# A change to a kernel

A Trainium2 kernel in Tile. Each change is traced through the code before it is run; then its result is given, and at the end why.

## The inputs

From the reference program:

~~~python
D_MODEL = 1024
BATCH = 1
SEQ = 512
DEPTH = 1
D_MIX = D_MODEL
HEAD_DIM = 64
SB_HEADS = 8
SB_WIDTH = SB_HEADS * HEAD_DIM
SG_HEADS = 8
SG_WIDTH = SG_HEADS * HEAD_DIM
D_IN = 3 * SB_WIDTH + 2 * SG_WIDTH
CHUNK = 128
Q_BLOCK = 128
N_GROUPS = 4
EXPERTS_PER_GROUP = 8
TOP_K = 2
D_EXPERT = 512
EPS = 1e-6
kernel_name = "hymba_style_stickbreak_sgmlp_hiermoe"
_drawn_inputs = setup_inputs
def setup_inputs(seed: int = 0) -> dict:
    key = jax.random.key(seed)
    ks = jax.random.split(key, 20)
    f32 = jnp.float32
    nrm = lambda k, shape, s: jax.random.normal(k, shape, f32) * s
    gain = lambda k, shape: 1.0 + 0.02 * jax.random.normal(k, shape, f32)
    L, G, E = DEPTH, N_GROUPS, EXPERTS_PER_GROUP
    return {
        "x": jax.random.normal(ks[0], (BATCH, SEQ, D_MODEL), f32),
        "attn_norm_g": gain(ks[1], (L, D_MODEL)),
        "w_in": nrm(ks[2], (L, D_MODEL, D_IN), D_MODEL ** -0.5),
        "sg_norm_g": gain(ks[3], (L, SG_WIDTH)),
        "w_spatial": nrm(ks[4], (L, SG_HEADS, CHUNK, CHUNK), CHUNK ** -0.5),
        "b_spatial": gain(ks[5], (L, SG_HEADS, CHUNK)),
        "sb_out_norm_g": gain(ks[6], (L, SB_WIDTH)),
        "sg_out_norm_g": gain(ks[7], (L, SG_WIDTH)),
        "w_out": nrm(ks[8], (L, D_MIX, D_MODEL), D_MIX ** -0.5),
        "ffn_norm_g": gain(ks[9], (L, D_MODEL)),
        "w_router_group": nrm(ks[10], (L, D_MODEL, G), D_MODEL ** -0.5),
        "b_router_group": nrm(ks[11], (L, G), 0.01),
        "w_router_expert": nrm(ks[12], (L, G, D_MODEL, E), D_MODEL ** -0.5),
        "b_router_expert": nrm(ks[13], (L, G, E), 0.01),
        "w_gate": nrm(ks[14], (L, G, E, D_MODEL, D_EXPERT), D_MODEL ** -0.5),
        "w_up": nrm(ks[15], (L, G, E, D_MODEL, D_EXPERT), D_MODEL ** -0.5),
        "w_down": nrm(ks[16], (L, G, E, D_EXPERT, D_MODEL), D_EXPERT ** -0.5),
        "final_norm_g": gain(ks[17], (D_MODEL,)),
    }
def setup_inputs(seed=0):
    import zlib
    import numpy as np
    out = dict(_drawn_inputs(seed))
    spreads = {}
    factors = {'sg_norm_g': 5.018,
     'b_spatial': 3.899,
     'sb_out_norm_g': 3.166,
     'sg_out_norm_g': 4.167,
     'ffn_norm_g': 3.012,
     'b_router_group': 4.4,
     'b_router_expert': 4.963,
     'final_norm_g': 2.876}
    for name, (base, spread) in spreads.items():
        noise = np.random.default_rng([zlib.crc32(name.encode()), seed]).standard_normal(out[name].shape)
        drawn = base * np.exp(spread * noise) if base else spread * noise
        out[name] = __import__('jax').numpy.asarray(drawn.astype(out[name].dtype))
    for name, factor in factors.items():
        out[name] = (out[name] * factor).astype(out[name].dtype)
    return out
~~~

## The kernel

This version passes the check below. Parts that the changes do not touch are left out, as marked.

~~~python
from contextlib import ExitStack
import concourse.bass as bass
import concourse.tile as tile
from concourse import mybir
from concourse.masks import make_identity
from concourse._compat import with_exitstack
F32 = mybir.dt.float32
F32R = mybir.dt.float32r
BF = mybir.dt.bfloat16
I32 = mybir.dt.int32
AF = mybir.ActivationFunctionType
OP = mybir.AluOpType
AX = mybir.AxisListType
ET = mybir.EngineType
PS = bass.MemoryType.PSUM
DR = bass.MemoryType.DRAM
P = 128
T = 512
NCH = 4
D = 1024
KD = 8
NH = 8
E = 32
F = 512
EPS = 1e-6
BIG = 1.0e30
SLOTS = 96
SL0 = 48
SL2 = 64
SL1 = SLOTS - SL0
R0 = SLOTS - SL2
PAD = 4096.0
NRB = 2
NP = 2
E0 = 0
GUU = (0, 1)
NRC = 0
NSB = 8
NYB = 3
CB = 1
EV = (0, 1)
SPL = (0, 0, 1, 1, 2, 3, 4, 5, 5, 6, 7, 8, 9, 9, 9, 9, 9, 9)
POOLP = ((0, 2), (0, 2), (0,))
@with_exitstack
def layer_kernel(ctx, tc, xr, xT, gT, w_inT, w_inR, sgg, wsT, bsp, sbg, sog, w_out, ffp, ffg, wr, br,
# ... lines 46 to 48 left out
    def bcast(ap2d, cols):
        return bass.AP(tensor=ap2d.tensor, offset=ap2d.offset, ap=[[0, P], [1, cols]])
    per = ctx.enter_context(tc.tile_pool(name="per", bufs=1))
    split = ctx.enter_context(tc.tile_pool(name="split", bufs=NSB))
    splits = [split] * NSB
    ringa = ctx.enter_context(tc.tile_pool(name="ringa", bufs=2))
    dram = ctx.enter_context(tc.tile_pool(name="dram", bufs=1, space=DR))
    h = per.tile([P, NCH, D], F32, name="h")
    xn_d = dram.tile([T, D], F32, name="xn_d")
    def raw_tile(name, pool=None):
        return (pool or ringa).tile([P, 4096], F32, tag="raw", name=name)
    def next_split():
        splits.append(splits.pop(0))
        return splits[-1]
    def more_splits(n, name, at):
        pool = ctx.enter_context(tc.tile_pool(name=name, bufs=n, side="right"))
        splits[at:at] = [pool] * n
    def split_piece(src, name, pool=False):
        hi, lo = (next_split().tile(list(src.shape), F32R, tag="hi", name=f"{i}_{name}") for i in ("hi", "lo"))
        nc.scalar.copy(hi, src)
        if pool:
            nc.gpsimd.tensor_tensor(lo, src, hi.bitcast(F32), op=OP.subtract)
        else:
            nc.vector.tensor_tensor(lo, src, hi.bitcast(F32), op=OP.subtract)
        return hi, lo
    def mm3(ps, l, r, first, last):
        (lh, ll), (rh, rl) = l, r
        nc.tensor.matmul(ps, lh, rh, start=first, stop=False)
        nc.tensor.matmul(ps, lh, rl, start=False, stop=False)
        nc.tensor.matmul(ps, ll, rh, start=False, stop=last)
    fea_s, feb_s, xtp = ExitStack(), ExitStack(), ExitStack()
    fea = fea_s.enter_context(tc.tile_pool(name="fea", bufs=1))
    fec = fea_s.enter_context(tc.tile_pool(name="fec", bufs=1))
    feb = feb_s.enter_context(tc.tile_pool(name="feb", bufs=1))
    xt = xtp.enter_context(tc.tile_pool(name="xtp", bufs=1, side="right")).tile([P, KD, T], F32, name="xt")
    gTs = per.tile([P, KD], F32, name="gTs")
    wqk = [raw_tile("wqk0").rearrange("p (b k c) -> p b k c", b=4, k=KD), None, None]
    wrow = [None, None]
    def load_wT(t_, i):
        dma(wqk[t_][:, i], w_inT[:, t_ * 4 + i])
    load_wT(0, 0)
    dma(gTs, gT)
# ... lines 91 to 96 left out
    def load_wR(i):
        wrow[i] = raw_tile(f"wr{i}").rearrange("p (k c) -> p k c", k=KD)
        for k in range(0, KD, 2):
            dma(wrow[i][:, k:k + 2], w_inR[:, i, k:k + 2])
    load_wR(0)
    load_wT(0, 2)
    load_wT(0, 3)
    nc.scalar.preload_act_table_set("natural_log_exp_and_others")
    identf = per.tile([P, P], F32, name="identf")
    make_identity(nc, identf)
    jp = feb.tile([P, P], I32, name="jp")
    nc.gpsimd.iota(jp, pattern=[[1, P]], base=0, channel_multiplier=-1)
    mhalf = per.tile([P, NCH], F32, name="mhalf")
    nc.gpsimd.memset(mhalf, -0.5)
    slotf = per.tile([P, P], F32, name="slotf")
    nc.gpsimd.iota(slotf, pattern=[[1, P]], base=0, channel_multiplier=0, allow_small_or_imprecise_dtypes=True)
    second = per.tile([P, 1], F32, name="second")
    sec = feb.tile([P, P], F32, name="sec")
    nc.gpsimd.iota(sec, pattern=[[1, SL2], [0, 2]], base=R0, channel_multiplier=0,
                   allow_small_or_imprecise_dtypes=True)
    nc.vector.scalar_tensor_tensor(sec, sec, 1.0, identf, op0=OP.mult, op1=OP.mult, accum_out=second)
    tlocf = per.tile([P, 1], F32, name="tlocf")
    nc.gpsimd.iota(tlocf, pattern=[[0, 1]], base=0, channel_multiplier=1, allow_small_or_imprecise_dtypes=True)
    nc.vector.tensor_tensor(second, second, tlocf, op=OP.subtract)
    codes = per.tile([P, NCH], F32, name="codes")
    nc.gpsimd.iota(codes, pattern=[[1, NCH]], base=-32, channel_multiplier=0, allow_small_or_imprecise_dtypes=True)
    tokc = per.tile([P, NCH], F32, name="tokc")
    nc.gpsimd.iota(tokc, pattern=[[P, NCH]], base=-int(PAD), channel_multiplier=1, allow_small_or_imprecise_dtypes=True)
    desc = per.tile([P, 32], F32, name="desc")
    nc.gpsimd.iota(desc, pattern=[[-1, 32]], base=32, channel_multiplier=0, allow_small_or_imprecise_dtypes=True)
    def rsqrt(dst, ms, n, add=EPS):
        nc.vector.tensor_scalar(ms, ms, add, None, op0=OP.add)
        nc.gpsimd.tensor_tensor(dst, ms, mhalf[:, :n], op=OP.pow)
    xhi = fea.tile([P, KD, T], F32R, tag="mh", name="xhi")
    xlo = fea.tile([P, KD, T], F32R, tag="ml", name="xlo")
    def split_T(t_, i):
        return split_piece(wqk[t_][:, i], f"w{t_}_{i}")
    wq0 = split_T(0, 0)
    for k in range(KD):
        nc.scalar.activation(xhi[:, k], xt[:, k], AF.Copy, scale=gTs[:, k:k + 1])
        nc.vector.scalar_tensor_tensor(xlo[:, k], xt[:, k], gTs[:, k:k + 1], xhi[:, k].bitcast(F32),
                                       op0=OP.mult, op1=OP.subtract)
    wk0 = split_T(0, 1)
    identb = feb.tile([P, P], BF, name="identb")
    nc.vector.tensor_copy(identb, identf)
    ucum = feb.tile([P, P], F32R, name="ucum")
    nc.vector.tensor_scalar(ucum, jp, 0.0, -1.0, op0=OP.is_le, op1=OP.mult)
    mones = feb.tile([P, P], F32R, name="mones")
    nc.vector.tensor_scalar(mones, jp, 0.0, -1.0, op0=OP.mult, op1=OP.add)
    cmask = feb.tile([P, P], BF, name="cmask")
    nc.vector.tensor_scalar(cmask, jp, 0.0, -BIG, op0=OP.is_le, op1=OP.mult)
    sggs = per.tile([P, NCH], F32, name="sggs")
    sbgs = per.tile([P, NCH], F32, name="sbgs")
    sogs = per.tile([P, NCH], F32, name="sogs")
    for t_, s_ in ((sggs, sgg), (sbgs, sbg), (sogs, sog)):
        dma(t_, s_)
    ms1 = per.tile([P, NCH], F32, name="ms1")
    rs1 = per.tile([P, NCH], F32, name="rs1")
    vgn = feb.tile([P, NCH, 512], F32, name="vgn")
    uT = feb.tile([P, NCH, T], F32, name="uT")
    sbT = feb.tile([P, NCH, T], F32, name="sbT")
    rsB = feb.tile([P, T], F32, name="rsB")
    xtp.close()
    att, attp, zps = ExitStack(), ExitStack(), ExitStack()
    ap_ = att.enter_context(tc.tile_pool(name="ap", bufs=1, side="right"))
    mp = attp.enter_context(tc.tile_pool(name="mp", bufs=2, space=PS))
    zp = zps.enter_context(tc.tile_pool(name="zp", bufs=2, space=PS))
    vr = ap_.tile([P, NCH, 512], F32, name="vr")
    def proj_T(t_, i, w=None, ps=None):
        w, wl = w or split_T(t_, i)
        if ps is None:
            ps = mp.tile([P, T], F32, tag="mm", name=f"pT{t_}_{i}")
        for k in range(KD):
            mm3(ps, (w[:, k], wl[:, k]), (xhi[:, k], xlo[:, k]), k == 0, k == KD - 1)
        return ps
    def proj_R(i, evac):
        pieces = [split_piece(wrow[i][:, 2 * j:2 * j + 2], f"w{i}_{j}") for j in range(4)]
        for c in range(NCH):
            ps = mp.tile([P, 512], F32, tag="mm", name=f"pR{i}_{c}")
            ts_ = slice(c * P, (c + 1) * P)
            for k in range(KD):
                hi, lo = pieces[k // 2]
                mm3(ps, (xhi[:, k, ts_], xlo[:, k, ts_]), (hi[:, k % 2], lo[:, k % 2]), k == 0, k == KD - 1)
            evac(c, ps)
    OFF = {0: 0, 1: 512, 3: 896, 2: 1024}
    ZW = 1280
    st, QK = {}, {}
    def evac_qk(hp, nm, ps, scale):
        t = ap_.tile([P, T], F32, tag=nm, name=f"{nm}{hp}")
        nc.vector.scalar_tensor_tensor(t, ps, scale, rsB, op0=OP.mult, op1=OP.mult)
        hi = ap_.tile([P, T], F32R, tag=nm + "h", name=f"{nm}h{hp}")
        lo = ap_.tile([P, T], F32R, tag=nm + "l", name=f"{nm}l{hp}")
        nc.scalar.copy(hi, t)
        nc.vector.tensor_tensor(lo, t, hi.bitcast(F32), op=OP.subtract)
        QK[hp, nm] = (hi, lo)
    def proj_qk(hp):
        i = 2 * (hp % 2)
        evac_qk(hp, "q", proj_T(hp // 2, i), 0.125)
        evac_qk(hp, "k", proj_T(hp // 2, i + 1), 1.0)
    def proj_qk0():
        zq = zp.tile([P, 3, T], F32, tag="z", name="zq")
# ... lines 198 to 211 left out
    def att_qk(hd):
        hp, r0 = hd // 2, (hd % 2) * 64
        z = zp.tile([P, 1536], F32, tag="z", name=f"z{hd}")
# ... lines 215 to 223 left out
        t = ap_.tile([P, ZW], F32, tag="t", bufs=2, name=f"t{hd}")
        hi = ap_.tile([P, ZW], F32R, tag="shi", bufs=2, name=f"shi{hd}")
        lo = ap_.tile([P, ZW], F32R, tag="slo", name=f"slo{hd}")
        zz = z[:, :ZW]
        nc.scalar.activation(t, zz, AF.Abs)
        nc.scalar.activation(t, t, AF.Exp, scale=-1.0)
# ... lines 230 to 232 left out
        nc.vector.tensor_tensor(lo, t, hi.bitcast(F32), op=OP.subtract)
        st[hd] = (z, t, hi, lo)
    def att_cum(hd):
        z, t, hi, lo = st[hd]
        for c in range(NCH):
            o = OFF[c]
            for cc in range(c, NCH):
                oo, ww = OFF[cc], T - cc * P
                lhs = ucum if cc == c else mones
                dst = z[:, o + (cc - c) * P:o + (cc - c) * P + ww]
                nc.tensor.matmul(dst, lhs, hi[:, oo:oo + ww], start=False, stop=False, skip_group_check=True)
                nc.tensor.matmul(dst, lhs, lo[:, oo:oo + ww], start=False, stop=cc == NCH - 1,
                                 skip_group_check=True)
        nc.scalar.activation(t, z[:, :ZW], AF.Exp)
    def att_av(hp):
        for c in range(NCH):
            o, w = OFF[c], T - c * P
            for r in range(2):
                hd = 2 * hp + r
                z, t = st[hd][:2]
                nc.tensor.matmul(z[r * 64:r * 64 + 64, c * P:512], vr[:, c, hd * 64:(hd + 1) * 64], t[:, o:o + w],
                                 start=c == 0, stop=c == NCH - 1, skip_group_check=True)
        for r in range(2):
            nc.vector.tensor_copy(sbT[r * 64:r * 64 + 64, hp], st[2 * hp + r][0][r * 64:r * 64 + 64, :512])
    sqs, rsb = {}, {}
    def branch_sq(b, src, hp):
        if hp == 0:
            sqs[b] = feb.tile([P, T], F32, name=f"sq{b}")
            nc.scalar.activation(sqs[b], src[:, hp], AF.Square)
        else:
            t = feb.tile([P, T], F32, tag="sqt", bufs=2, name=f"sqt{b}_{hp}")
            nc.scalar.activation(t, src[:, hp], AF.Square)
            nc.gpsimd.tensor_tensor(sqs[b], sqs[b], t, op=OP.add)
    def branch_split(b, src, g, hp):
        nc.scalar.activation(mh[:, b * 4 + hp], src[:, hp], AF.Copy, scale=g[:, hp:hp + 1])
        nc.vector.scalar_tensor_tensor(ml[:, b * 4 + hp], src[:, hp], g[:, hp:hp + 1],
                                       mh[:, b * 4 + hp].bitcast(F32), op0=OP.mult, op1=OP.subtract)
    def branch_scale(b):
        pm = mp.tile([P, T], F32, tag="mm", name=f"pm{b}")
        for c in range(NCH):
            nc.tensor.matmul(pm[:, c:c + 1], sqs[b][:, c * P:(c + 1) * P], meanc, start=True, stop=True,
                             skip_group_check=True)
        msb = per.tile([P, NCH], F32, name=f"msb{b}")
        nc.vector.tensor_copy(msb, pm[:, :NCH])
        rsb[b] = per.tile([P, NCH], F32, name=f"rb{b}")
        rsqrt(rsb[b], msb, NCH)
    meanc = per.tile([P, 1], F32, name="meanc")
    nc.vector.memset(meanc, 1.0 / 512.0)
    wst = feb.tile([P, NH, P], F32, name="wst")
    bB = feb.tile([P, NCH, P], F32, name="bB")
# ... lines 283 to 298 left out
    ringb = ctx.enter_context(tc.tile_pool(name="ringb", bufs=NRB, side="right"))
    more_splits(4, "split2", len(splits))
    keep = ctx.enter_context(tc.tile_pool(name="keep", bufs=1, side="right"))
# ... lines 302 to 305 left out
    tril = feb.tile([P, P], F32, name="tril")
# ... lines 307 to 312 left out
    W = {}
    nraw = [0]
    def load_w(e, i):
        t_ = raw_tile(f"r{e}_{i}", rings[nraw[0] % len(rings)])
        nraw[0] += 1
        n = 4 if (e, i) == (E - 1, 2) else NP if e >= E0 else 1
        for j in range(n):
            js = slice(j * 4096 // n, (j + 1) * 4096 // n)
            dma(t_[:, js], (w_gate, w_up, w_down)[i][e][:, js])
        W.setdefault(e, [None] * 3)[i] = t_
    order = [(0, 0), (0, 1)] + [x for e in range(1, E - 1) for x in ((e, 0), (e - 1, 2), (e, 1))]
    order += [(E - 1, 0), (E - 1, 1), (E - 2, 2), (E - 1, 2)]
    nload = [0]
    def load_next(n=1):
        for x in order[nload[0]:nload[0] + n]:
            load_w(*x)
        nload[0] += n
    rings = [ringb] * NRB + [ringa] * 2
    load_next(NRB)
    wrs = fec.tile([P, KD, 36], F32, name="wrs")
    dma(wrs, wr)
    ffgs = fec.tile([P, KD], F32, name="ffgs")
    dma(ffgs, ffg)
    brB = fec.tile([P, 36], F32, name="brB")
    dma(brB, bcast(br, 36))
    msv = per.tile([P, NCH], F32, name="msv")
    rsv = per.tile([P, NCH], F32, name="rsv")
    def ev_vg(c, ps):
        nc.scalar.activation(vgn[:, c], ps, AF.Gelu_apprx_tanh, scale=rs1[:, c:c + 1])
        sq_ = feb.tile([P, T], F32, tag="sqt", bufs=2, name=f"sqv{c}")
        nc.scalar.activation(sq_, vgn[:, c], AF.Square, scale=512.0 ** -0.5, accum_out=msv[:, c:c + 1])
        rsqrt(rsv[:, c:c + 1], msv[:, c:c + 1], 1)
        nc.vector.tensor_scalar(vgn[:, c], vgn[:, c], rsv[:, c:c + 1], None, op0=OP.mult)
    proj_R(1, ev_vg)
    for hp in range(NCH):
        nc.vector.tensor_tensor(uT[:, hp], proj_T(2, hp), rsB, op=OP.mult)
        nc.scalar.activation(uT[:, hp], uT[:, hp], AF.Gelu_apprx_tanh)
    nc.scalar.preload_act_table_set("natural_log_exp_and_others")
    wo = [None, None]
    for b in (0, 1):
# ... lines 353 to 355 left out
    mh = fea.tile([P, KD, T], F32R, tag="mh", name="mhi")
    ml = fea.tile([P, KD, T], F32R, tag="ml", name="mlo")
    zps.close()
    wp = ExitStack()
    op_ = wp.enter_context(tc.tile_pool(name="op", bufs=3, space=PS))
    tp = wp.enter_context(tc.tile_pool(name="tp", bufs=1, space=PS))
    rp = wp.enter_context(tc.tile_pool(name="rp", bufs=1, space=PS))
    PW = {}
    def split_wo(b, n, i):
        src = wo[b][:, 2 * i:2 * i + 2, n * 512:(n + 1) * 512]
        PW.setdefault((b, n), []).append(split_piece(src, f"o{b}_{n}_{i}"))
    def wo_mm(ps, b, n, c, *ks):
        ts_ = slice(c * P, (c + 1) * P)
        for k in ks:
            hi, lo = PW[b, n][k // 2]
            mm3(ps, (mh[:, b * 4 + k, ts_], ml[:, b * 4 + k, ts_]), (hi[:, k % 2], lo[:, k % 2]), k == 0, k == 3)
    def wo_add(ps, b, n, c):
        cs = slice(n * 512, (n + 1) * 512)
        nc.vector.scalar_tensor_tensor(h[:, c, cs], ps, rsb[b][:, c:c + 1], h[:, c, cs], op0=OP.mult, op1=OP.add)
    def mix(hp):
        mx = mp.tile([P, T], F32, tag="mm", name=f"mx{hp}")
        for c in range(NCH):
            for r in range(2):
                hd = 2 * hp + r
                nc.tensor.matmul(mx[r * 64:(r + 1) * 64, c * P:(c + 1) * P], vgn[:, c, hd * 64:(hd + 1) * 64],
                                 wst[:, hd], start=True, stop=True, skip_group_check=True)
        tmp = feb.tile([P, T], F32, tag="sqt", bufs=2, name=f"tm{hp}")
        nc.vector.scalar_tensor_tensor(tmp.rearrange("p (c t) -> p c t", c=NCH), mx.rearrange("p (c t) -> p c t", c=NCH),
                                       sggs[:, hp:hp + 1], bB[:, hp, None, :].to_broadcast([P, NCH, P]),
                                       op0=OP.mult, op1=OP.add)
        nc.vector.tensor_tensor(uT[:, hp], uT[:, hp], tmp, op=OP.mult)
    XS, PC, GU, HS, YS, SG, SEL = {}, {}, {}, {}, {}, {}, {}
    def split_w(e, i, *pcs, pool=None):
        for pc in pcs:
            src = W[e][i][:, pc * 1024:(pc + 1) * 1024].rearrange("p (a c) -> p a c", a=2)
            PC[e, i, pc] = split_piece(src, f"e{e}_{i}_{pc}", pc in (POOLP[i] if pool is None else pool))
    early_splits = [(split_wo, 0, 1, 1), (split_wo, 1, 0, 0), (split_wo, 1, 0, 1), (split_wo, 1, 1, 0),
                    (split_wo, 1, 1, 1)]
    early_splits += [(split_w, 0, 0, pc) for pc in range(4)]
    def ahead(u):
        for f_ in early_splits[SPL[u]:SPL[u + 1]]:
            f_[0](*f_[1:])
            if f_ in ((split_wo, 0, 1, 1), (split_w, 0, 0, 0), (split_w, 0, 0, 3)):
                load_next()
    for n, i in ((0, 0), (0, 1), (1, 0)):
        split_wo(0, n, i)
# ... lines 402 to 412 left out
    for u in range(8):
        n, c = divmod(u, 4)
        ps = op_.tile([P, 512], F32, tag="o", name=f"o0_{n}_{c}")
# ... lines 416 to 427 left out
    early = ctx.enter_context(tc.tile_pool(name="early", bufs=1, side="right"))
    xg = early.tile([SLOTS, D], F32, name="xg")
    nc.gpsimd.memset(xg, 0.0)
    rws = ExitStack()
    rw = rws.enter_context(tc.tile_pool(name="rw", bufs=1))
    ffB = rw.tile([P, KD, P], F32, name="ffB")
    dma(ffB, bcast(ffp, D))
    trib = rw.tile([P, P], BF, name="trib")
    nc.gpsimd.tensor_scalar(trib, slotf, tlocf, None, op0=OP.is_gt)
    onesb = rw.tile([P, P], BF, name="onesb")
    nc.gpsimd.memset(onesb, 1.0)
    def labels(t_, *runs):
        o = 0
        for v, w, m in runs:
            nc.gpsimd.iota(t_[:, o:o + w * m], pattern=[[1, w], [0, m]], base=v, channel_multiplier=0,
                           allow_small_or_imprecise_dtypes=True)
            o += w * m
    lab1 = rw.tile([P, SL1], F32, name="lab1")
    labels(lab1, (SL2, R0, 1), (SL0, SL2 - SL0, 1))
    perm = early.tile([P, 2, P], F32, name="perm")
    nc.gpsimd.memset(perm, -1.0)
    labels(perm[:, 0], (SL2, R0, 1), (SL0, SL2 - SL0, 1), (0, SL0, 1))
    labels(perm[:, 1], (SL0, SL2 - SL0, 2), (0, SL0, 2))
    nc.gpsimd.tensor_scalar(perm, perm, tlocf, None, op0=OP.is_equal)
    lg = rp.tile([P, NCH, 36], F32, name="lg")
    pos_ps = rp.tile([P, 160], F32, name="pos_ps")
    sps = mp.tile([P, 64], F32, tag="mm", name="sps")
    msh = rw.tile([P, 2, NCH], F32, name="msh")
    rs2 = per.tile([P, NCH], F32, name="rs2")
    L = rw.tile([P, NCH, 36], F32, name="L")
    G4 = L[:, :, :4]
    gm = rw.tile([P, NCH], F32, name="gm")
    m1 = rw.tile([P, NCH], F32, name="m1")
    m2 = rw.tile([P, NCH], F32, name="m2")
    oab = keep.tile([P, 2, NCH, 32], BF, name="oab")
    code = rw.tile([P, 2, NCH, 2, 32], BF, name="code")
    soh = rw.tile([P, 2, NCH, SL0], BF, name="soh")
    pos = keep.tile([P, 2, NCH], F32, name="pos")
    hT, xn = {}, {}
    def rt(name, *shape, dt=F32):
        return rw.tile([P, *shape], dt, name=name)
    def tred(o, i, op):
        nc.vector.tensor_reduce(o, i, axis=AX.X, op=op)
    def square(c, n):
        sq_ = rw.tile([P, 512], BF, tag="sq", bufs=1, name=f"rsq{c}_{n}")
        nc.scalar.activation(sq_, h[:, c, n * 512:(n + 1) * 512], AF.Square,
                             scale=1.0 / 32.0, accum_out=msh[:, n, c:c + 1])
        if n == 0:
            nc.vector.tensor_scalar(msh[:, 0, c:c + 1], msh[:, 0, c:c + 1], EPS, None, op0=OP.add)
        else:
            rsqrt(rs2[:, c:c + 1], msh[:, 1, c:c + 1], 1, msh[:, 0, c:c + 1])
    def with_gain(c, n, eng):
        if n == 0:
            xn[c] = rw.tile([P, KD, P], F32, tag="xn", bufs=2, name=f"xn{c}")
        ps_ = slice(n * 64, (n + 1) * 64)
        eng.tensor_tensor(xn[c][:, :, ps_], h[:, c, n * 512:(n + 1) * 512].rearrange("t (p k) -> t k p", k=KD),
                          ffB[:, :, ps_], op=OP.mult)
    def store_xn(c):
        nc.scalar.activation(xn[c], xn[c], AF.Copy, scale=rs2[:, c:c + 1])
        dma(xn_d[c * P:(c + 1) * P], xn[c])
    def turn(c, n):
        pt = tp.tile([P, 512], F32, tag="pt", name=f"pt{c}_{n}")
        for k in range(4):
            kk = n * 4 + k
            nc.tensor.transpose(pt[:, k * P:(k + 1) * P], h[:, c, kk * P:(kk + 1) * P], identf)
        hT[c, n] = rw.tile([P, 4, P], F32, tag="hT", bufs=2, name=f"hT{c}_{n}")
        nc.scalar.copy(hT[c, n], pt.rearrange("p (k t) -> p k t", k=4))
    def logits(c, n):
        for k in range(4):
            nc.tensor.matmul(lg[:, c], hT[c, n][:, k], wrs[:, n * 4 + k], start=n == 0 and k == 0,
                             stop=n == 1 and k == 3, skip_group_check=True)
    def first_max(name, val, mx, n):
        sc = rw.tile([P, n], F32, tag=f"sc{n}", bufs=2, name=name + "_s")
        m = rw.tile([P, 1], F32, tag="fm", bufs=4, name=name + "_m")
        nc.vector.scalar_tensor_tensor(sc, val, mx, desc[:, :n], op0=OP.is_equal, op1=OP.mult)
        yield
        tred(m, sc, OP.max)
        yield
        return sc, m
    def route(c):
# ... lines 508 to 513 left out
        pen = rw.tile([P, 4], F32, tag="pen", bufs=2, name=f"pen{c}")
        nc.vector.tensor_scalar(pen, sc, m, -BIG, op0=OP.not_equal, op1=OP.mult)
        yield
        em = rw.tile([P, 32], F32, tag="em", bufs=2, name=f"em{c}")
# ... lines 518 to 535 left out
    def go(n, *gens):
        for _ in range(n):
            for g in gens:
                next(g, None)
    def pos_mm(c):
        ms = [(trib if cc == c else onesb, oab[:, w, cc]) for cc in range(c + 1) for w in range(2)]
        for i, (l_, r_) in enumerate(ms):
            nc.tensor.matmul(pos_ps[:, c * 32:(c + 1) * 32], l_, r_, start=i == 0, stop=i == len(ms) - 1,
                             skip_group_check=True)
    def positions(c):
        for w in range(2):
            jk = rw.tile([P, 32], F32, tag="jk", bufs=2, name=f"jk{c}_{w}")
            nc.vector.scalar_tensor_tensor(jk, pos_ps[:, c * 32:(c + 1) * 32], 1.0, oab[:, w, c], op0=OP.mult,
                                           op1=OP.mult, accum_out=pos[:, w, c:c + 1])
        nc.vector.tensor_tensor(soh[:, :, c], slotf[:, None, :SL0].to_broadcast([P, 2, SL0]),
                                pos[:, :, c:c + 1].to_broadcast([P, 2, SL0]), op=OP.is_equal)
    def onehot(oh, lab, n, sh):
        nc.vector.tensor_tensor(oh[:, :, :n], lab[:, None, :n].to_broadcast([P, 8, n]),
                                sh.rearrange("p w c -> p (w c)")[:, :, None].to_broadcast([P, 8, n]), op=OP.is_equal)
    def shifted(base, pool, name):
        sh = pool.tile([P, 2, NCH], F32, tag="ssh", bufs=1, name=f"ssh{name}")
        nc.vector.tensor_scalar(sh, pos, float(-base), None, op0=OP.add)
        return sh
    def rows_mm(ps, oh, cs, n):
        for c in cs:
            for w in range(2):
                nc.tensor.matmul(ps[:n], oh[:, w, c], code[:, w, c].rearrange("p a e -> p (a e)"),
                                 start=w == 0 and c == 0, stop=w == 1 and c == NCH - 1, skip_group_check=True)
    def rows(ps, name, n):
        tl = rw.tile([P, 32], F32, tag="stl", bufs=1, name=f"stl{name}")
        nc.vector.tensor_scalar(tl[:n], ps[:n, :32], PAD, None, op0=OP.add)
        gi = keep.tile([P, 32], I32, name=f"gi{name}")
        nc.vector.scalar_tensor_tensor(gi[:n], ps[:n, 32:], 128.0, tl[:n], op0=OP.mult, op1=OP.add)
        return gi
    R = [route(c) for c in range(NCH)]
    for u in range(9):
        c, n = divmod(u, 2)
        pc, pn = divmod(u - 1, 2)
        if u < 8:
            ps = op_.tile([P, 512], F32, tag="o", name=f"o1_{n}_{c}")
            wo_mm(ps, 1, n, c, 0, 1)
        if 3 <= u < 8:
            go(12 if u == 7 else 8, R[(u - 3) // 2])
        if u > 0:
            if u == 8:
                go(8, R[2])
            square(pc, pn)
            turn(pc, pn)
            with_gain(pc, pn, nc.vector if u == 8 else nc.gpsimd)
            if u == 8:
                pos_mm(2)
# ... lines 587 to 595 left out
        if u > 0:
            logits(pc, pn)
        if u in (3, 5, 7):
            store_xn((u - 3) // 2)
        if u == 6:
            rows_mm(sps, soh, (0,), SL0)
        if u == 8:
            rows_mm(sps, soh, (1, 2), SL0)
        ahead(u + 8)
    store_xn(3)
    go(16, R[3])
    pos_mm(3)
    positions(3)
    rows_mm(sps, soh, (3,), SL0)
    for c in range(NCH):
        for w in range(2):
            nc.tensor.matmul(pos_ps[:, 128:160], onesb, oab[:, w, c], start=c == 0 and w == 0,
                             stop=c == NCH - 1 and w == 1, skip_group_check=True)
    GI = [rows(sps, "a", SL0)]
    def gather(e, part):
        n, o = ((SL0, SL1), (SL1, 0))[part]
        gi = GI[part]
        nc.gpsimd.indirect_dma_start(out=xg[o:o + n], out_offset=None, in_=xn_d,
                                     in_offset=bass.IndirectOffsetOnAxis(ap=gi[:n, e:e + 1], axis=0),
                                     bounds_check=T - 1, oob_is_err=False)
    counts = {}
    def count(e, en):
        if (e, en) not in counts:
            counts[e, en] = nc.values_load(cnt[:1, e:e + 1], engines=[en], min_val=0, max_val=T)
        return counts[e, en]
    def over(e):
        with tc.If(count(e, ET.Pool) > SL0):
            gather(e, 1)
    gather(0, 0)
    split_w(0, 1, 0, 1)
    cnt = keep.tile([P, 33], I32, name="cnt")
    nc.vector.tensor_copy(cnt[:, :32], pos_ps[:, 128:160])
    gb = tp.tile([P, 64], F32, tag="pt", name="spsb")
    onehot(soh.rearrange("p w c s -> p (w c) s"), lab1, SL1, pos)
    rows_mm(gb, soh, range(NCH), SL1)
    GI.append(rows(gb, "b", SL1))
    over(0)
    cmx = rt("cmx", 1)
    tred(cmx, pos_ps[:, 128:160], OP.max)
    nc.vector.tensor_copy(cnt[:, 32:33], cmx)
    gd = keep.tile([P, NCH, 4], F32, name="gd")
    nc.vector.tensor_tensor(gd, G4, gm[:, :, None].to_broadcast([P, NCH, 4]), op=OP.subtract)
    dd = keep.tile([P, NCH], F32, name="dd")
    nc.vector.tensor_tensor(dd, m2, m1, op=OP.subtract)
    cw = keep.tile([P, 2, NCH], F32, name="cw")
    two = keep.tile([P, 32], F32, name="two")
    nc.vector.tensor_scalar(two, pos_ps[:, 128:160], float(SL2), None, op0=OP.is_le)
    rsel = keep.tile([P, 32], F32, name="rsel")
# ... lines 649 to 653 left out
    mo = ctx.enter_context(tc.tile_pool(name="mo", bufs=1))
    tokf = mo.tile([P, T], mybir.dt.int16, name="tokf")
    nc.gpsimd.iota(tokf, pattern=[[1, T]], base=0, channel_multiplier=0)
    cf = mo.tile([P, 8, 2, 32], F32, tag="oh", bufs=2, name="cf")
    def weights():
        ge = mo.tile([P, NCH, 4], F32, name="ge")
        nc.scalar.activation(ge, gd, AF.Exp)
        gs, rr, den = (mo.tile([P, NCH], F32, name=n) for n in ("gs", "rr", "den"))
        tred(gs, ge, OP.add)
        nc.scalar.activation(rr, dd, AF.Exp)
        nc.vector.scalar_tensor_tensor(den, rr, 1.0, gs, op0=OP.add, op1=OP.mult)
        nc.vector.reciprocal(cw[:, 0], den)
        nc.vector.tensor_tensor(cw[:, 1], cw[:, 0], rr, op=OP.mult)
        for w in range(2):
            for i, v in enumerate((tokc, cw[:, w])):
                nc.vector.tensor_tensor(cf[:, w * NCH:(w + 1) * NCH, i], oab[:, w],
                                        v[:, :, None].to_broadcast([P, NCH, 32]), op=OP.mult)
    def slot_tables(ps, oh):
        for i in range(8):
            nc.tensor.matmul(ps, oh[:, i], cf[:, i].rearrange("p a e -> p (a e)"), start=i == 0, stop=i == 7)
    psg = ctx.enter_context(tc.tile_pool(name="psg", bufs=2, space=PS))
    psm = ctx.enter_context(tc.tile_pool(name="psm", bufs=6, space=PS))
    def bank(name, *shape):
        return psm.tile([P, *shape], F32, tag="m", name=name)
    def parts(xs, x):
        nc.scalar.copy(xs[:, :, :SLOTS, 0], x)
        nc.vector.tensor_tensor(xs[:, :, :SLOTS, 1], x, xs[:, :, :SLOTS, 0].bitcast(F32), op=OP.subtract)
    xs2 = [mo.tile([P, KD, P, 2], F32R, name=f"xs_{i}") for i in range(2)]
    hs1 = mo.tile([P, 4, P, 2], F32R, name="hs")
    for t_ in (*xs2, hs1):
        nc.vector.tensor_scalar(t_[:, :, SLOTS:].rearrange("p k s a -> p k (s a)"),
                                identf[:, None, :2 * R0].to_broadcast([P, t_.shape[1], 2 * R0]), 0.0, None,
                                op0=OP.mult)
    def prep(e):
        xs = xs2[e % 2]
        for n in range(2):
            px = bank(f"px{e}_{n}", 4, SLOTS)
            for k in range(4):
                kk = 4 * n + k
                nc.tensor.transpose(px[:, k], xg[:, kk * P:(kk + 1) * P], identf[:SLOTS, :SLOTS])
            ks = slice(4 * n, 4 * n + 4)
            parts(xs[:, ks], px)
        XS[e] = xs
        SEL[e] = mo.tile([P, SLOTS], F32, tag="sel", bufs=2, name=f"sel{e}")
        nc.vector.tensor_scalar(SEL[e], slotf[:, :SLOTS], rsel[:, e:e + 1], None, op0=OP.is_equal)
    def product(e, blocks, first, last):
        mm = nc.tensor.matmul
        with tc.If(count(e, ET.PE) > SL2) as cmp:
            for (x, hi, lo, ps), f_, l_ in zip(blocks, first, last):
                mm(ps, x[:, :, 0], hi, start=f_, stop=False, skip_group_check=True)
                mm(ps, x[:, :, 0], lo, start=False, stop=False, skip_group_check=True)
                mm(ps, x[:, :, 1], hi, start=False, stop=l_, skip_group_check=True)
        with cmp.Else():
            for (x, hi, lo, ps), f_, l_ in zip(blocks, first, last):
                xa = x[:, R0:SLOTS].rearrange("p s a -> p (s a)")
                mm(ps, xa, hi, start=f_, stop=False, skip_group_check=True)
                mm(ps, xa, lo, start=False, stop=l_, skip_group_check=True)
    def gate_up(e, i):
        ps = GU[e, i] = psg.tile([P, F], F32, tag="gu", name=f"gu{e}_{i}")
        product(e, [(XS[e][:, k], PC[e, i, k // 2][0][:, k % 2], PC[e, i, k // 2][1][:, k % 2], ps)
                    for k in range(KD)], [k == 0 for k in range(KD)], [k == KD - 1 for k in range(KD)])
    def evac(e, i, eng=None, pool=None):
        SG[e, i] = (pool or mo).tile([P, 4, P], F32, tag="hi" if pool else "sg", name=f"sg{e}_{i}")
        (nc.scalar.copy, nc.vector.tensor_copy)[EV[i] if eng is None else eng](
            SG[e, i], GU[e, i].rearrange("s (p j) -> s j p", j=4))
    def turned(e, i):
        ft = bank(f"ft{e}_{i}", 4, SLOTS)
        for j in range(4):
            nc.tensor.matmul(ft[:, j], SG[e, i][:, j], SEL[e], start=True, stop=True, skip_group_check=True)
        return ft
    def act_gate(e):
        g = mo.tile([P, 4, SLOTS], F32, tag="g", name=f"g{e}")
        nc.scalar.activation(g, turned(e, 0), AF.Silu)
        SG[e] = g
    def act_up(e, hs=None):
        t_ = SG[e]
        nc.vector.tensor_tensor(t_, turned(e, 1), SG[e], op=OP.mult)
        HS[e] = hs1 if hs is None else hs
        parts(HS[e], t_)
    def down(e):
        YS[e] = [bank(f"y{e}_{n}", 512) for n in range(2)]
        b = [(j, n) for j in range(4) for n in range(2)]
        product(e, [(HS[e][:, j], PC[e, 2, j][0][:, n], PC[e, 2, j][1][:, n], YS[e][n]) for j, n in b],
                [j == 0 for j, _ in b], [j == 3 for j, _ in b])
    def results(e, ph=None, pl=None, tag=None):
        if tag is None:
            yh = mo.tile([P, D], F32R, tag="yh", bufs=NYB, name=f"yh{e}")
            yl = mo.tile([P, D], F32R, tag="yl", bufs=NYB, name=f"yl{e}")
        else:
            yh, yl = ph.tile([P, D], F32R, tag=tag, name=f"yh{e}"), pl.tile([P, D], F32R, tag=tag, name=f"yl{e}")
        for n in range(2):
            cs = slice(n * 512, (n + 1) * 512)
            nc.scalar.activation(yh[:, cs], YS[e][n], AF.Copy, scale=tab[:, 1, e:e + 1])
            nc.vector.scalar_tensor_tensor(yl[:, cs], YS[e][n], tab[:, 1, e:e + 1], yh[:, cs].bitcast(F32),
                                           op0=OP.mult, op1=OP.subtract)
        YS[e] = (yh, yl)
    OHT = {}
    def target(e, at=None):
        OHT[e] = mo.tile([P, T], F32R, tag="oh", bufs=2, name=f"oh{e}") if at is None else at
        (nc.vector if at is None else nc.gpsimd).tensor_scalar(OHT[e], tokf, tab[:, 0, e:e + 1], None, op0=OP.is_equal)
    def add_rows(ps, e, u, first, last):
        (yh, yl), oh = YS[e], OHT[e]
        c, n = divmod(u, 2)
        for i, y in enumerate((yh, yl)):
            nc.tensor.matmul(ps, oh[:, c * P:(c + 1) * P], y[:, n * 512:(n + 1) * 512], start=first and i == 0,
                             stop=last and i == 1)
    def into_h(ps, u):
        c, n = divmod(u, 2)
        cs = slice(n * 512, (n + 1) * 512)
        nc.vector.tensor_tensor(h[:, c, cs], ps, h[:, c, cs], op=OP.add)
    def combine(es, *units):
        for u in units:
            ps = bank(f"cb{es[0]}_{u}", 512)
            for e in es:
                add_rows(ps, e, u, e == es[0], e == es[-1])
            into_h(ps, u)
    tab = keep.tile([P, 2, 32], F32, name="tab")
    def tables():
        tabd = mo.tile([P, 2, 32], F32, name="tabd")
        ohf = mo.tile([P, 8, SLOTS], F32, tag="yh", bufs=NYB, name="ohf")
        onehot(ohf, slotf, SLOTS, pos)
        ps = bank("pst", 64)
        slot_tables(ps[:SLOTS], ohf)
        nc.vector.tensor_copy(tabd[:SLOTS].rearrange("p a e -> p (a e)"), ps[:SLOTS])
        pst = [bank(f"pst{i}", 2, 32) for i in range(2)]
        for i in range(2):
            nc.tensor.matmul(pst[i].rearrange("p a e -> p (a e)"), perm[:SLOTS, i],
                             tabd[:SLOTS].rearrange("p a e -> p (a e)"), start=True, stop=True)
        nc.vector.tensor_copy(tab, pst[0])
        nc.vector.tensor_tensor(tabd, pst[1], tab, op=OP.subtract)
        nc.vector.tensor_tensor(tabd, tabd, two[:, None, :].to_broadcast([P, 2, 32]), op=OP.mult)
        nc.vector.tensor_tensor(tab, tab, tabd, op=OP.add)
        nc.vector.tensor_scalar(tab[:, 0], tab[:, 0], PAD, None, op0=OP.add)
    EN = [ET.PE, ET.Activation, ET.DVE, ET.Pool, ET.SP]
    def big(e, nm, gi, tf):
        def tl(name, *shape):
            return mo.tile([P, *shape], F32, tag="yh", bufs=NYB, name=name + nm)
        def weights_of(i):
            for j in range(4):
                w = mo.tile([P, 1024], F32, tag="yl", bufs=NYB, name=f"w2{nm}_{i}_{j}")
                dma(w, (w_gate, w_up, w_down)[i][e][:, j * 1024:(j + 1) * 1024])
                yield j, w
        xg2 = tl("xg2", D)
        nc.gpsimd.memset(xg2, 0.0)
        nc.gpsimd.indirect_dma_start(out=xg2, out_offset=None, in_=xn_d,
                                     in_offset=bass.IndirectOffsetOnAxis(ap=gi[:, e:e + 1], axis=0),
                                     bounds_check=T - 1, oob_is_err=False)
        x2 = tl("x2", KD, P)
        for n in range(2):
            px = bank(f"p2{nm}_{n}", 4, P)
            for k in range(4):
                kk = 4 * n + k
                nc.tensor.transpose(px[:, k], xg2[:, kk * P:(kk + 1) * P], identf)
            nc.vector.tensor_copy(x2[:, 4 * n:4 * n + 4], px)
        pg = []
        for i in range(2):
            ps = bank(f"g2{nm}_{i}", F)
            for j, w in weights_of(i):
                for a in range(2):
                    nc.tensor.matmul(ps, x2[:, 2 * j + a], w[:, a * 512:(a + 1) * 512], start=j == 0 and a == 0,
                                     stop=j == 3 and a == 1)
            pg.append(ps)
        g2 = tl("gg", 4, P)
        nc.scalar.activation(g2, pg[0].rearrange("s (p j) -> s j p", j=4), AF.Silu)
        nc.vector.tensor_tensor(g2, pg[1].rearrange("s (p j) -> s j p", j=4), g2, op=OP.mult)
        ft = bank(f"f2{nm}", 4, P)
        for j in range(4):
            nc.tensor.transpose(ft[:, j], g2[:, j], identf)
        h2 = tl("h2", 4, P)
        nc.vector.tensor_copy(h2, ft)
        y2 = tl("y2", D)
        py = [bank(f"yy{nm}_{n}", 512) for n in range(2)]
        for j, w in weights_of(2):
            for n in range(2):
                nc.tensor.matmul(py[n], h2[:, j], w[:, n * 512:(n + 1) * 512], start=j == 0, stop=j == 3)
        for n in range(2):
            nc.scalar.activation(y2[:, n * 512:(n + 1) * 512], py[n], AF.Copy, scale=tf[:, 1, e:e + 1])
        oh = tl("o2", T)
        nc.vector.tensor_scalar(oh, tokf, tf[:, 0, e:e + 1], None, op0=OP.is_equal)
        for c in range(NCH):
            for n in range(2):
                cs = slice(n * 512, (n + 1) * 512)
                ps = bank(f"c2{nm}_{c}_{n}", 512)
                nc.tensor.matmul(ps, oh[:, c * P:(c + 1) * P], y2[:, cs], start=True, stop=True)
                nc.vector.tensor_tensor(h[:, c, cs], ps, h[:, c, cs], op=OP.add)
    def beyond():
        n_max = nc.values_load(cnt[:1, 32:33], engines=EN, min_val=0, max_val=T)
        with tc.If(n_max > SLOTS):
            for j in range(4):
                with tc.If(n_max > SLOTS + j * P):
                    oh2 = mo.tile([P, 8, P], F32, tag="yh", bufs=NYB, name=f"oh2{j}")
                    onehot(oh2, slotf, P, shifted(SLOTS + P * j, mo, f"x{j}"))
                    ps = bank(f"pt2{j}", 2, 32)
                    slot_tables(ps.rearrange("p a e -> p (a e)"), oh2)
                    tf = mo.tile([P, 2, 32], F32, tag="tf", name=f"tf{j}")
                    gi = mo.tile([P, 32], I32, tag="gi2", name=f"gi2{j}")
                    nc.vector.tensor_copy(tf, ps)
                    nc.vector.tensor_scalar(tf[:, 0], tf[:, 0], PAD, None, op0=OP.add)
                    nc.vector.tensor_copy(gi, tf[:, 0])
                    for e in range(E):
                        n_e = nc.values_load(cnt[:1, e:e + 1], engines=EN, min_val=0, max_val=T)
                        with tc.If(n_e > SLOTS + j * P):
                            big(e, f"{e}_{j}", gi, tf)
    split_w(0, 1, 2, 3, pool=(2,))
    load_next()
    prep(0)
    weights()
    gather(1, 0)
    over(1)
    for e in range(E - 1):
        due = ((e - 3, e - 2), range(4)) if e % 2 else ((e - 4, e - 3), range(4, 8))
        es, units = due if e > 2 else ((), ())
        if e > 0:
            evac(e - 1, 1)
        if e > 1:
            split_w(e, 0, 2, 3)
            load_next()
        gate_up(e, 0)
        if e == 0:
            split_w(1, 0, 0, 1, pool=(1,))
        if e == 1:
            tables()
            beyond()
        if e > 0:
            split_w(e - 1, 2, 0, 1)
        evac(e, 0)
        if e == 0:
            split_w(1, 0, 2, 3, pool=())
            load_next()
            gate_up(e, 1)
        else:
            act_up(e - 1)
            split_w(e - 1, 2, 2, 3)
            load_next()
        prep(e + 1)
        if e + 2 < E:
            gather(e + 2, 0)
            over(e + 2)
        act_gate(e)
        if e > 0:
            combine(es, *units[:CB])
            down(e - 1)
            split_w(e, 1, 0, 1)
            combine(es, *units[CB:])
            if e % 2 == 0:
                target(e - 2)
                target(e - 1)
            split_w(e, 1, 2, 3)
            load_next()
            results(e - 1)
            gate_up(e, 1)
            split_w(e + 1, 0, 0, 1)
    a, b = E - 2, E - 1
    es = (a - 2, a - 1)
    last = {}
    def adds(u, *es_):
        new = u not in last
        if new:
            last[u] = psg.tile([P, F], F32, tag="gu", name=f"cl{u}") if u in GUU else bank(f"cl{u}", 512)
        for e in es_:
            add_rows(last[u], e, u, new and e == es_[0], e == b)
    split_w(b, 0, 2, 3, pool=(2,))
    load_next()
    evac(a, 1, 0)
    gate_up(b, 0)
    split_w(b, 1, 0, 1, pool=(0,))
    evac(b, 0, 0, next_split())
    split_w(b, 1, 2, pool=(2,))
    act_up(a)
    split_w(b, 1, 3, pool=())
    load_next()
    combine(es, 0)
    act_gate(b)
    split_w(a, 2, 0, 1, pool=(0,))
    for i, e in enumerate((a, b)):
        target(e, xs2[E % 2][:, 4 + 2 * i:6 + 2 * i].rearrange("p k s a -> p (k s a)"))
    combine(es, 1, 2)
    gate_up(b, 1)
    split_w(a, 2, 2, 3, pool=(3,))
    evac(b, 1, 0)
    combine(es, 3)
    split_w(b, 2, 0, pool=(0,))
    act_up(b, xs2[E % 2][:, :4])
    split_w(b, 2, 1, pool=())
    down(a)
    finB = next_split().tile([P, D], F32, tag="hi", name="finB")
    dma(finB, bcast(fing, D))
    split_w(b, 2, 2, 3, pool=(2,))
    combine(es, 4)
    results(a)
    combine(es, 5)
    down(b)
    for u in (0, 1):
        adds(u, a)
    results(b, next_split(), next_split(), "hi")
    adds(6, *es)
    ms3 = per.tile([P, NCH, 2], F32, name="ms3")
    rs3 = per.tile([P, NCH], F32, name="rs3")
    sq3 = next_split().tile([P, 512], F32, tag="hi", name="sq3")
    o = [next_split().tile([P, D], F32, tag="hi", name=f"o{c}") for c in range(NCH)]
    def squares(c, n):
        cs = slice(n * 512, (n + 1) * 512)
        nc.scalar.activation(sq3, h[:, c, cs], AF.Square, scale=1.0 / 32.0, accum_out=ms3[:, c, n:n + 1])
    def mean(c):
        nc.vector.tensor_scalar(ms3[:, c, :1], ms3[:, c, :1], ms3[:, c, 1:], EPS, op0=OP.add, op1=OP.add)
        nc.gpsimd.tensor_tensor(rs3[:, c:c + 1], ms3[:, c, :1], mhalf[:, :1], op=OP.pow)
    def gained(c, *ns):
        cs = slice(ns[0] * 512, ns[-1] * 512 + 512)
        nc.gpsimd.tensor_tensor(o[c][:, cs], h[:, c, cs], finB[:, cs], op=OP.mult)
        return c, cs
    def scaled(c, cs, act=False):
        if act:
            nc.scalar.activation(o[c][:, cs], o[c][:, cs], AF.Copy, scale=rs3[:, c:c + 1])
        else:
            nc.vector.scalar_tensor_tensor(o[c][:, cs], h[:, c, cs], rs3[:, c:c + 1], finB[:, cs], op0=OP.mult,
                                           op1=OP.mult)
        dma(out[c * P:(c + 1) * P, cs], o[c][:, cs])
    halves = slice(0, 512), slice(512, D)
    def unit(u):
        c, n = divmod(u, 2)
        adds(u, *((a, b) if c > 0 else (b,)))
        into_h(last[u], u)
        squares(c, n)
# ... lines 977 to 1005 left out
    def cols(v, n):
        return c(v.reshape(n, P).T)
# ... lines 1008 to 1031 left out
_OUT = (1, 512, 1024)
def kernel(**inputs):
# ... lines 1034 to 1038 left out
    aps = {k: nc.dram_tensor(k, a.shape, mybir.dt.from_np(a.dtype), kind="ExternalInput").ap()
           for k, a in arrays.items()}
    res = nc.dram_tensor("res", (T, D), F32, kind="ExternalOutput").ap()
# ... lines 1042 to 1046 left out
~~~

## The check

Each version is built for the chip and then run in the instruction-level simulator with its race detector on. The run must end, and the outputs must be finite and agree with the reference within bounds. A version can fail by a data race, a semaphore race, a deadlock, NaN or inf, wrong values, a read of memory that it has not written, or a refusal by the build. The simulator fills memory that was never written with NaN and refuses most reads of bytes that still belong to an earlier tile. Tile gives a tile its slot at its first write; tiles of one tag take their slots in the order in which the code first writes them, while other ready work may be reordered; a deadlock over slots is found when the kernel is built.

## Change 1, to the kernel above

~~~diff
--- before.py
+++ after.py
@@ -63,13 +63,19 @@
     def more_splits(n, name, at):
         pool = ctx.enter_context(tc.tile_pool(name=name, bufs=n, side="right"))
         splits[at:at] = [pool] * n
-    def split_piece(src, name, pool=False):
-        hi, lo = (next_split().tile(list(src.shape), F32R, tag="hi", name=f"{i}_{name}") for i in ("hi", "lo"))
+    def split_piece(src, name, pool=False, at=None, later=None):
+        if at is None:
+            hi, lo = (next_split().tile(list(src.shape), F32R, tag="hi", name=f"{i}_{name}") for i in ("hi", "lo"))
+        else:
+            hi, lo = (at[0].tile(list(src.shape), F32R, tag=t_, bufs=at[1], name=f"{t_}_{name}")
+                      for t_ in ("yh", "yl"))
         nc.scalar.copy(hi, src)
-        if pool:
-            nc.gpsimd.tensor_tensor(lo, src, hi.bitcast(F32), op=OP.subtract)
+        def low():
+            (nc.gpsimd if pool else nc.vector).tensor_tensor(lo, src, hi.bitcast(F32), op=OP.subtract)
+        if later is None:
+            low()
         else:
-            nc.vector.tensor_tensor(lo, src, hi.bitcast(F32), op=OP.subtract)
+            later.append(low)
         return hi, lo
     def mm3(ps, l, r, first, last):
         (lh, ll), (rh, rl) = l, r
@@ -385,10 +391,10 @@
                                        op0=OP.mult, op1=OP.add)
         nc.vector.tensor_tensor(uT[:, hp], uT[:, hp], tmp, op=OP.mult)
     XS, PC, GU, HS, YS, SG, SEL = {}, {}, {}, {}, {}, {}, {}
-    def split_w(e, i, *pcs, pool=None):
+    def split_w(e, i, *pcs, pool=None, at=None, later=None):
         for pc in pcs:
             src = W[e][i][:, pc * 1024:(pc + 1) * 1024].rearrange("p (a c) -> p a c", a=2)
-            PC[e, i, pc] = split_piece(src, f"e{e}_{i}_{pc}", pc in (POOLP[i] if pool is None else pool))
+            PC[e, i, pc] = split_piece(src, f"e{e}_{i}_{pc}", pc in (POOLP[i] if pool is None else pool), at, later)
     early_splits = [(split_wo, 0, 1, 1), (split_wo, 1, 0, 0), (split_wo, 1, 0, 1), (split_wo, 1, 1, 0),
                     (split_wo, 1, 1, 1)]
     early_splits += [(split_w, 0, 0, pc) for pc in range(4)]
@@ -603,6 +609,10 @@
             rows_mm(sps, soh, (1, 2), SL0)
         ahead(u + 8)
     store_xn(3)
+    nc.scalar.preload_act_table_set("exp_and_others")
+    low = []
+    split_w(0, 1, 0, pool=(0,))
+    split_w(0, 1, 1, 2, pool=(1,), later=low)
     go(16, R[3])
     pos_mm(3)
     positions(3)
@@ -627,7 +637,6 @@
         with tc.If(count(e, ET.Pool) > SL0):
             gather(e, 1)
     gather(0, 0)
-    split_w(0, 1, 0, 1)
     cnt = keep.tile([P, 33], I32, name="cnt")
     nc.vector.tensor_copy(cnt[:, :32], pos_ps[:, 128:160])
     gb = tp.tile([P, 64], F32, tag="pt", name="spsb")
@@ -635,6 +644,10 @@
     rows_mm(gb, soh, range(NCH), SL1)
     GI.append(rows(gb, "b", SL1))
     over(0)
+    for f_ in low:
+        f_()
+    split_w(0, 1, 3, pool=())
+    load_next()
     cmx = rt("cmx", 1)
     tred(cmx, pos_ps[:, 128:160], OP.max)
     nc.vector.tensor_copy(cnt[:, 32:33], cmx)
@@ -661,6 +674,7 @@
         gs, rr, den = (mo.tile([P, NCH], F32, name=n) for n in ("gs", "rr", "den"))
         tred(gs, ge, OP.add)
         nc.scalar.activation(rr, dd, AF.Exp)
+        nc.scalar.preload_act_table_set("silu_and_others")
         nc.vector.scalar_tensor_tensor(den, rr, 1.0, gs, op0=OP.add, op1=OP.mult)
         nc.vector.reciprocal(cw[:, 0], den)
         nc.vector.tensor_tensor(cw[:, 1], cw[:, 0], rr, op=OP.mult)
@@ -681,9 +695,8 @@
     xs2 = [mo.tile([P, KD, P, 2], F32R, name=f"xs_{i}") for i in range(2)]
     hs1 = mo.tile([P, 4, P, 2], F32R, name="hs")
     for t_ in (*xs2, hs1):
-        nc.vector.tensor_scalar(t_[:, :, SLOTS:].rearrange("p k s a -> p k (s a)"),
-                                identf[:, None, :2 * R0].to_broadcast([P, t_.shape[1], 2 * R0]), 0.0, None,
-                                op0=OP.mult)
+        nc.scalar.activation(t_[:, :, SLOTS:].rearrange("p k s a -> p k (s a)"),
+                             identf[:, None, :2 * R0].to_broadcast([P, t_.shape[1], 2 * R0]), AF.Copy, scale=0.0)
     def prep(e):
         xs = xs2[e % 2]
         for n in range(2):
@@ -854,55 +867,69 @@
                         n_e = nc.values_load(cnt[:1, e:e + 1], engines=EN, min_val=0, max_val=T)
                         with tc.If(n_e > SLOTS + j * P):
                             big(e, f"{e}_{j}", gi, tf)
-    split_w(0, 1, 2, 3, pool=(2,))
-    load_next()
     prep(0)
-    weights()
+    split_w(1, 0, 0, 1, 2, pool=(0,), at=(mo, NYB))
     gather(1, 0)
     over(1)
-    for e in range(E - 1):
+    gate_up(0, 0)
+    split_w(1, 0, 3, pool=())
+    load_next()
+    evac(0, 0)
+    split_w(0, 2, 0, 1, 2, pool=(0,))
+    gate_up(0, 1)
+    split_w(0, 2, 3, pool=())
+    load_next()
+    prep(1)
+    gather(2, 0)
+    over(2)
+    act_gate(0)
+    evac(0, 1)
+    split_w(1, 1, 0, 1, 2, pool=(1,))
+    gate_up(1, 0)
+    weights()
+    tables()
+    act_up(0)
+    split_w(1, 1, 3, pool=())
+    load_next()
+    evac(1, 0)
+    prep(2)
+    gather(3, 0)
+    over(3)
+    act_gate(1)
+    down(0)
+    beyond()
+    split_w(2, 0, 0, 1)
+    results(0)
+    gate_up(1, 1)
+    for e in range(2, E - 1):
         due = ((e - 3, e - 2), range(4)) if e % 2 else ((e - 4, e - 3), range(4, 8))
         es, units = due if e > 2 else ((), ())
-        if e > 0:
-            evac(e - 1, 1)
-        if e > 1:
-            split_w(e, 0, 2, 3)
-            load_next()
+        evac(e - 1, 1)
+        split_w(e, 0, 2, 3)
+        load_next()
         gate_up(e, 0)
-        if e == 0:
-            split_w(1, 0, 0, 1, pool=(1,))
-        if e == 1:
-            tables()
-            beyond()
-        if e > 0:
-            split_w(e - 1, 2, 0, 1)
+        split_w(e - 1, 2, 0, 1)
         evac(e, 0)
-        if e == 0:
-            split_w(1, 0, 2, 3, pool=())
-            load_next()
-            gate_up(e, 1)
-        else:
-            act_up(e - 1)
-            split_w(e - 1, 2, 2, 3)
-            load_next()
+        act_up(e - 1)
+        split_w(e - 1, 2, 2, 3)
+        load_next()
         prep(e + 1)
         if e + 2 < E:
             gather(e + 2, 0)
             over(e + 2)
         act_gate(e)
-        if e > 0:
-            combine(es, *units[:CB])
-            down(e - 1)
-            split_w(e, 1, 0, 1)
-            combine(es, *units[CB:])
-            if e % 2 == 0:
-                target(e - 2)
-                target(e - 1)
-            split_w(e, 1, 2, 3)
-            load_next()
-            results(e - 1)
-            gate_up(e, 1)
-            split_w(e + 1, 0, 0, 1)
+        combine(es, *units[:CB])
+        down(e - 1)
+        split_w(e, 1, 0, 1)
+        combine(es, *units[CB:])
+        if e % 2 == 0:
+            target(e - 2)
+            target(e - 1)
+        split_w(e, 1, 2, 3)
+        load_next()
+        results(e - 1)
+        gate_up(e, 1)
+        split_w(e + 1, 0, 0, 1)
     a, b = E - 2, E - 1
     es = (a - 2, a - 1)
     last = {}
~~~

### Trace

1. Hunks in order.
- `split_piece`: `at` places hi/lo in pool `mo` under tags "yh"/"yl" with `bufs=NYB`; `later` defers the `lo` subtraction.
- `split_w`: passes `at` and `later` on.
- After `store_xn(3)`: a table preload; pieces (0,1,0), (0,1,1), (0,1,2) are split early, the last two with `lo` deferred.
- `split_w(0, 1, 0, 1)` removed after `gather(0, 0)`.
- After `over(0)`: the deferred subtractions, piece (0,1,3), `load_next()`.
- `weights`: a second preload.
- Zero padding of `xs2`, `hs1` moves from VectorE to ScalarE.
- Experts 0 and 1 are unrolled and reordered; the loop starts at e = 2. Touched, among others: tag "hi" of the split pools, the raw ring, "yh", "yl", "oh", "sg", "g", "gu", "m".

2. Weight loads against `order` = (0,0),(0,1),(1,0),(0,2),(1,1),(2,0),(1,2),(2,1),(3,0). Before: `load_next(NRB)` gives indices 0, 1; `ahead` holds three calls, giving 2, 3, 4. Those fire by SPL[12], with part of the early `ahead` range in lines left out, so that part is not traced. Old code up to the end of e = 1: one before the loop, one at e = 0, two at e = 1, so indices 5 to 8. New code: after (0,1,3), (1,0,3), (0,2,3), (1,1,3), also four, indices 5 to 8. Each `W[e][i]` exists at its use: (1,0), (0,2), (1,1) are indices 2 to 4, (2,0) is index 5, (1,2) index 6, (2,1) index 7.

3. Raw slots. `rings = [ringb]*2 + [ringa]*2`, so index j+4 takes the slot of index j. Index 5 follows the full split of (0,1), index 6 of (1,0), index 7 of (0,2), index 8 of (1,1). The splits now run in load order and every load follows the last reader of its slot. At e = 2 index 9 follows `split_w(2, 0, 2, 3)`, index 5. No cycle here.

4. Split capacity. `splits` has 8 entries of `split`, and `more_splits(4, "split2", ...)` adds 4: 12 tiles of 4 KiB, two per piece, six pieces, as far as printed (lines 649 to 653 are left out). Rotation is round robin: call n reuses roughly the slot of call n−12. Number the pieces in order of the split calls: `split_wo` 8 pieces (1 to 8), (0,0,0..3) are 9 to 12. Old code then split (0,1,0), (0,1,1) as 13, 14 before `prep(0)`: live set 9 to 14, six pieces, exactly 12 tiles. It placed (0,1,2), (0,1,3) after lines 649 to 653 but before `prep(0)` and `gate_up(0, 0)`.

5. That old placement tests the count. Pieces 15, 16 were written on ScalarE, VectorE and, for the `lo` of (0,1,2), GpSimd ahead of `parts` in `prep(0)`; (0,0,*) are read only in `gate_up(0, 0)`. Eight pieces were live at once, 16 tiles. Either a further `more_splits` sits in lines left out (the `at` argument of `more_splits` allows an insertion at the front), or other ready work was reordered past the waiting writes. The printed lines show 12 tiles up to line 648.

6. New code before line 649. Calls: 13 (0,1,0), 14 (0,1,1), 15 (0,1,2) after `store_xn(3)`, 16 (0,1,3) after `over(0)`. All four come before lines 649 to 653, so by the printed lines all draw from the 12-entry list. Count the pool of each tile. Calls before `more_splits` all go to `split`; the list afterwards is S×8, T×4, and rotates. Between `more_splits` and piece 9: `proj_R(1)` 4 pieces, `proj_T(2, hp)` 4 pieces, 8 `split_wo`, together 32 tiles; 32 mod 12 = 8. With 12 entries, pieces 9, 10 take T×4; pieces 11, 12, 13, 14 take S×8; pieces 15, 16 take T×4 again. If the left-out lines shift the offset, 16 consecutive calls still exceed 12 slots. So with 12 entries piece 15, (0,1,2), would need the slots of piece 9, (0,0,0), and piece 16 those of piece 10. They are released only after `gate_up(0, 0)`.

7. Is the wait a cycle, or can Tile reorder around it? In that case `nc.scalar.copy(hi, src)` of piece 15 waits for a slot until `gate_up(0, 0)` ends. `gate_up(0, 0)` needs `XS[0]` from `prep(0)`, which needs `xg` from `gather(0, 0)` and `over(0)`; none reads piece 15 as data. But `over(0)` opens `tc.If(count(e, ET.Pool) > SL0)`, and `product` opens `tc.If(count(e, ET.PE) > SL2)`. An `If` block is scheduled as a discrete unit, with nothing outside interleaved. The hi write of piece 15 stands before the `If` of `over(0)`, the writes of piece 16 before the `If` of `over(1)` and of `gate_up(0, 0)`, while the freeing reads are inside that last `If`. Moreover piece 16's `lo` is followed by `load_next()`, and lines 649 to 653 with the pool `mo` follow; pools closed there (such as `rw`, `fea`) are not tied to the split tiles. Whether work written before an `If` may sink past it, the Trainium skill does not say. The old code had pieces 15, 16 before `over(1)` and the `If` of `gate_up(0, 0)` and passed, which fits either extra slots added in lines left out or such sinking.

8. The change itself bears on step 5. `split_w(1, 0, 0, 1, 2, at=(mo, NYB))` borrows "yh"/"yl" for three pieces, then (1,0,3) and (0,2,0..2) follow `gate_up(0, 0)`: live at `gate_up(0, 1)` are (0,1,0..3), (1,0,3), (0,2,0..2), eight pieces, 16 tiles. In the steady loop, at `down(e-1)` four pieces of (e−1,2) are live and `split_w(e, 1, ...)` follows; before `gate_up(e, 0)` four pieces, then four more. The tail holds `finB`, yh, yl, `sq3` and four `o`. A later pool of 4 would give 16, but only for calls after its creation. Line 299 to 305 and 416 to 427 are also partly left out; a `more_splits` at 416 to 427 (before `early`, side right, after `feb` closes) would give 16 tiles before piece 13 and close step 6. The printed lines do not settle it.

9. Tags "yh", "yl". Three pieces take all three slots of each, shape [P, 2, 512], 4 KiB, equal to `yh` [P, D]. They are read in `gate_up(1, 0)`; `ohf` (tag "yh") is first written in `tables()`, after it. `results(0)` and `beyond()` come later. The order holds.

10. Deferred `lo`. `low` closes over the call's own `lo`, `hi`, `src`, `pool`; both run before `gate_up(0, 1)`. GpSimd reads SBUF only. First writes under tag "hi": hi14, hi15, lo14, lo15; no extra slot.

11. `cf`, `tab`, `cw`. `weights()` writes `cf`, `tables()` reads it and writes `tab` before `results(0)`; `beyond()` reads `cf` before `target(0)` at e = 2 takes tag "oh". `xg` overwrite: `gather(n+1)` follows `prep(n)` each time.

12. "sg", "g", "gu", each traced: SG(0,1) is written by `evac(0, 1)`, read in `act_up(0)`, then `evac(1, 0)`. `g` of expert 0 is read in `act_up(0)` before `act_gate(1)`. `hs1` is read by `down(0)` before `act_up(1)`. GU(1,0) follows `evac(0, 0)`; GU(1,1) follows `evac(0, 1)`. `prep(2)` rewrites `xs2[0]` after `gate_up(0, 1)`. `down(0)` holds two "m" banks across `beyond()`, whose `big` needs at most four more of six.

13. Padding: `identf` is finite, times 0.0 gives 0; ScalarE already writes F32R in `split_piece`. All three preloaded names are set names; Silu's set is not listed in the Trainium skill.

14. Weighing. Data order and indices close everywhere. The open item is the slot count of steps 6 to 8: with 16 split tiles, which the passing code's eight live pieces imply, the new order fits exactly. The riskiest access is `split_w(0, 1, 3, pool=())`, closed by that count if the last four slots precede it; otherwise a slot deadlock at build. A pass is forecast, deadlock the main alternative.

Verdict before the run: it passes the check (chance of passing: 57 in 100).

### Result

The version deadlocked.

~~~text
DeadlockException: Deadlock detected!
Tile pt20_2593 (needed by I-2587, BassTileConditionalBlock from kernel.py::854) is waiting for a slot of tag 'm' of pool 'psm' (bufs=6); only 2 of that tag's slots are held (by y0_0_2530, y0_1_2531), but this control-flow block can't start until as many are free as its body uses.
If the tiles on a line above must be live at the same time, raise bufs= for their tag or give some of them another tag.
  line 1069, in kernel: with tile.TileContext(nc) as tc:
~~~

## Trying a fix

The message says that the conditional block that first writes `pt20` cannot start: it waits for slots of tag "m" in pool `psm`, where 6 exist and 2 are held by `y0_0` and `y0_1`. These come from `down(0)`, which the change puts before `beyond()`, and only `results(0)`, after `beyond()`, reads them last. Step 12 allowed the block four banks. Its body cycles through pt2, p2, g2, f2, yy and c2 tiles, more than six in all, and the block must have its whole slot use free at entry, so four free banks do not suffice. The block must start with none held. Moving it after `results(0)` would leave `yh0` and `yl0` holding slots of tags "yh" and "yl", which it also cycles through. Directly after `tables()`, as in the passing kernel, all three tags are free.

~~~diff
--- before.py
+++ after.py
@@ -889,4 +889,5 @@
     weights()
     tables()
+    beyond()
     act_up(0)
     split_w(1, 1, 3, pool=())
@@ -898,5 +899,4 @@
     act_gate(1)
     down(0)
-    beyond()
     split_w(2, 0, 0, 1)
     results(0)
~~~

After `tables()`, every earlier "m" bank has had its last reader, the borrowed "yh" and "yl" pieces were last read in `gate_up(1, 0)`, and `ohf` in `slot_tables`. So all six banks and three slots of each tag can come free before the block. `cf`, `cnt` and `two` are already written. The main risk is a second slot wait among the split pieces, whose total rests on left-out lines; at most eight appear live, as in the passing kernel. Chance of passing: 82 in 100.

The patched version passed the check.

The run confirms that moving `beyond()` to directly after `tables()` ends the deadlock and that the slots of the split pieces suffice in this order; the patched version was not run on a chip. The patch cures the fault. It keeps every other part of the change and gives up only the work ordered between `tables()` and the block. By the code, the place between `act_gate(1)` and `down(0)` would also serve, though no run shown tried it.

## Why change 1 failed

The deciding rule comes from the message: a control-flow block starts only when as many slots of a tag are free as its body uses. It needs them free at entry. A tile that is written before the block and last read after it therefore closes a cycle as soon as the body needs its slot, unless that read can be reordered ahead of the block.

In the original kernel `beyond()` ran at `e == 1`, right after `tables()` and before `down(0)`, so no "m" tile had a reader after the block.

On a chip. The build stops while the instructions are being ordered, so no program exists and nothing reaches a chip.

The trace in hindsight. Step 12 reached the place and closed it wrongly: "`down(0)` holds two "m" banks across `beyond()`, whose `big` needs at most four more of six." It counted tiles as for straight-line code. Step 7 had already noted that an `If` is scheduled as a discrete unit, but applied that only to the split tiles. The printed `big` makes 15 `bank` tiles inside the `If`.

Steps 6 to 8 and 14 ranked the "hi" slots as the main risk. The patched version keeps the same split calls and passes, so they are no fault. Whether further slots in the left-out lines or the reordering of ready work lets them fit, the printed lines do not settle. Step 14 was wrong to leave the "hi" count as the only open item, since the "m" demand of the block was open too.

To carry over. When a change moves a `tc.If` block, or moves other work across one, list for each tag that its body allocates the tiles written before the block and last read after it. Count the body's demand as all the slots that its tiles of that tag use, not as its peak of live tiles.
